# A change to a kernel

A Trainium2 kernel in Tile. Each change is traced through the code before it is run; then its result is given, and at the end why.

## The inputs

From the reference program:

~~~python
D_MODEL = 1024
BATCH = 1
SEQ = 512
DEPTH = 2
D_RNN = 1024
RNN_BLOCKS = 16
RNN_BLOCK = D_RNN // RNN_BLOCKS
CONV_WIDTH = 4
LRU_C = 8.0
N_HEADS = 16
QK_NOPE = 64
QK_ROPE = 32
V_HEAD = 64
Q_LORA = 384
KV_LORA = 256
ROPE_THETA = 10000.0
Q_BLOCK = 128
D_MIX = N_HEADS * V_HEAD
IN_WIDTH = 2 * D_RNN + Q_LORA + KV_LORA + QK_ROPE + 2 * D_MIX
D_FF = 3 * D_MODEL
FFN_CONV_WIDTH = 3
ALPHA = (2 * DEPTH) ** 0.25
BETA = (8 * DEPTH) ** -0.25
EPS = 1e-6
NEG_INF = -1e30
HY_WIDTH = D_MODEL // 4
HY_GROUPS = 4
ATT_WIDTH = D_MODEL // 2
ATT_HEADS = 4
ATT_HEAD_DIM = ATT_WIDTH // (2 * ATT_HEADS)
POOL_WINDOWS = (2, 4, 8, 16)
POOL_WIDTH = D_MODEL - HY_WIDTH - ATT_WIDTH
POOL_GROUP = POOL_WIDTH // len(POOL_WINDOWS)
IN_WIDTH_2 = 3 * HY_WIDTH + 3 * ATT_WIDTH + POOL_WIDTH
ROPE_THETA_2 = 500000.0
ROPE_DIM = ATT_HEAD_DIM // 4
HY_EMB = 33
HY_BANDS = (HY_EMB - 1) // 2
HY_FILTER_HIDDEN = 64
HY_DECAY_TARGET = 1e-2
HY_FAST_DECAY = 0.3
HY_SLOW_DECAY = 1.5
HY_SHIFT = 0.0
def setup_inputs(seed=0):
    out = dict(first_inputs(seed))
    for name, value in second_inputs(seed + 1).items():
        if name != "x":
            out[name + "_2"] = value
    return out
def setup_inputs(seed=0):
    import zlib
    import numpy as np
    out = dict(_drawn_inputs(seed))
    spreads = {}
    factors = {'gx_b': 8.0,
     'ga_b': 27.099,
     'q_norm_g': 8.0,
     'kv_norm_g': 8.0,
     'ffn_conv_b': 3.672,
     'hy_conv_b_2': 3.948,
     'hy_fb1_2': 6.194,
     'hy_freq1_2': 5.392,
     'hy_fb2_2': 4.656,
     'hy_freq2_2': 5.101,
     'att_lq1_2': 7.924,
     'att_lk1_2': 5.522,
     'att_lk2_2': 11.13,
     'att_subln_g_2': 3.466,
     'pool_b_2': 7.706,
     'pool_scale_2': 4.454,
     'moe_bgc_2': 7.952,
     'moe_bgf_2': 25.298,
     'ple_bg_2': 26.165,
     'att_lq2_2': 4.401}
    for name, (base, spread) in spreads.items():
        noise = np.random.default_rng([zlib.crc32(name.encode()), seed]).standard_normal(out[name].shape)
        drawn = base * np.exp(spread * noise) if base else spread * noise
        out[name] = jnp.asarray(drawn.astype(out[name].dtype))
    for name, factor in factors.items():
        out[name] = (out[name] * factor).astype(out[name].dtype)
    return out
~~~

## The kernel

This version passes the check below. Parts that the changes do not touch are left out, as marked.

~~~python
import math
from contextlib import ExitStack
from itertools import chain
import numpy as np
import concourse.bass as bass
import concourse.tile as tile
from concourse import mybir
F32 = mybir.dt.float32
F32R = mybir.dt.float32r
BF16 = mybir.dt.bfloat16
I32 = mybir.dt.int32
AF = mybir.ActivationFunctionType
OP = mybir.AluOpType
AX = mybir.AxisListType
DEPTH = 2
S = 512
D = 1024
P = 128
NT = S // P
# ... lines 20 to 25 left out
        self.parts, self.at, self.n = [], {}, 0
    def add(self, key, a):
        a = np.ascontiguousarray(a)
        self.at[key] = (self.n, a.shape[1])
# ... lines 30 to 32 left out
        return np.ascontiguousarray(np.concatenate(self.parts, axis=1))
def fold(v):
    return np.asarray(v).reshape(-1, P).T
def mtile(w, cols):
    a = w[:, cols]
    k, m = a.shape
    return a.reshape(k // P, P, m).transpose(1, 0, 2).reshape(P, -1)
def lay_out(i):
    A = {}
# ... lines 42 to 46 left out
    win, gates, uq, uk, uv, wup = [], [], [], [], [], []
# ... lines 48 to 51 left out
    for l in range(DEPTH):
# ... lines 53 to 56 left out
        t += [mtile(w, o_kr + np.tile(pe, 4))]
        for m in range(8):
            t += [mtile(w, o + P * m + r) for o in (o_x, o_g, o_a, o_b)]
        win.append(np.stack(t))
        gt = np.zeros((8, P, 2 * P), np.float32)
# ... lines 62 to 65 left out
        gates.append(gt)
        w = g["w_uq"][l]
        t = []
        for m in range(8):
            a, b = 2 * m * 96, (2 * m + 1) * 96
            ev = mtile(w, a + np.concatenate([nope, 64 + pe, 64 + sw]))
            od = mtile(w, b + np.concatenate([64 + pe, 64 + sw, nope]))
            t.append(np.concatenate([ev, od], axis=1))
        uq.append(np.stack(t))
        w = g["w_ukv"][l]
        t = []
        for m in range(8):
            t.append(mtile(w, np.concatenate([2 * m * P + nope, (2 * m + 1) * P + nope])))
        uk.append(np.stack(t).reshape(2, 4, P, 256).transpose(0, 2, 1, 3).reshape(2, P, 1024))
        vc = np.concatenate([h * P + 64 + nope for h in range(16)])
        uv.append(w[:, vc].reshape(2, P, 1024))
        w = g["w_up"][l]
        t = []
        for m in range(24):
            t += [mtile(w, P * m + r), mtile(w, 3072 + P * m + r)]
        wup.append(np.stack(t))
    A["w_in"], A["w_gate"], A["w_uq"], A["w_uk"], A["w_uv"] = map(np.stack, (win, gates, uq, uk, uv))
    A["w_out"] = g["w_out"].reshape(DEPTH, 8, P, D)
    A["w_up"] = np.stack(wup)
    A["w_down"] = g["w_down"].reshape(DEPTH, 24, P, D)
    A["ln"] = np.stack([np.stack([g[n][l] for n in ("ln1_g", "ln1_b", "ln2_g", "ln2_b")])
                        for l in range(DEPTH)]).reshape(DEPTH * 4, 1, D)
    V = Cols()
# ... lines 94 to 109 left out
    lay_out2(g, A, V)
    A["vec"] = V.array()
    A["ident"] = np.eye(P, dtype=np.float32)
    A["mask"] = np.where(rr[:, None] >= rr[None, :], 0.0, NEG).astype(np.float32)
    return A, V.at
# ... lines 115 to 121 stand in the diff
        for h in range(4):
            t += [mtile(w, 1280 + P * h + r), mtile(w, 768 + P * h + r)]
# ... lines 124 to 140 stand in the diff
    pw = np.zeros((DEPTH, P, 2, P), f4)
    for l in range(DEPTH):
        for j in range(4):
            t, o = divmod(j, 2)
            pw[l, 64 * o:64 * o + 64, t, 64 * o:64 * o + 64] = g["pool_w_2"][l, j]
# ... lines 146 to 154 stand in the diff
    f2 = np.zeros((P, P), f4)
    f3 = np.zeros((DEPTH, P, 512), f4)
    for l in range(DEPTH):
        c = slice(64 * l, 64 * l + 64)
        f1[:33, c] = g["hy_fw1_2"][l]
        f2[c, c] = g["hy_fw2_2"][l]
        f3[l, c] = g["hy_fw3_2"][l]
    A["fw1"], A["fw2"], A["fw3"] = f1, f2, f3
    for n in ("hy_fb1_2", "hy_freq1_2", "hy_fb2_2", "hy_freq2_2"):
        V.add(n, g[n].reshape(P, 1))
    for l in range(DEPTH):
# ... lines 166 to 170 left out
        V.add(("pb", l), fold(g["pool_b_2"][l].reshape(-1)))
        V.add(("psc", l), fold(g["pool_scale_2"][l]))
    t = np.linspace(0.0, 1.0, S, dtype=f4)[:, None]
    wpos = (f4(2.0 * math.pi) * np.arange(S, dtype=f4)[:, None] / f4(S)).astype(f4)
    bands = np.linspace(1e-4, 15, 16, dtype=f4)[None, :]
    z = np.concatenate([t, np.cos(wpos * bands), -np.sin(wpos * bands)], axis=-1).astype(f4)
    zT = np.zeros((P, S), f4)
    zT[:33] = z.T
    A["zT"] = zT
    de = np.linspace(math.log(1e-2) / 1.5, math.log(1e-2) / 0.3, 256, dtype=f4)[None, :]
    wd = np.exp(-t * np.abs(de)).astype(f4)
    wb = wd.copy()
    wb[0] = 0.0
    A["wind"] = np.concatenate([wd, wb], axis=1).reshape(4, P, 512)
# ... lines 185 to 189 left out
    a = np.stack([C, Sn]).reshape(2, 4, P, 4, P)
    A["dft"] = a.transpose(3, 2, 1, 0, 4).reshape(4, P, 1024).astype(f4)
    cf = np.full(S, 2.0 / 1024)
    cf[0] = 1.0 / 1024
    IC, IS = np.cos(ph).T * cf[:, None], np.sin(ph).T * cf[:, None]
    IS[0] = alt / 1024
    A["idft"] = np.concatenate([IC, IS], axis=1).reshape(4, P, 1024).astype(f4)
    Z = np.zeros((4, P, P), f4)
    Z[:, :, 0] = alt.reshape(4, P)
    A["alt"] = Z.transpose(1, 0, 2).reshape(P, 512)
    inv = np.power(f4(500000.0), -np.arange(0, 16, 2, dtype=f4) / f4(16)).astype(f4)
    ang = np.arange(S, dtype=f4)[:, None] * inv[None, :]
    C2, S2 = np.ones((P, S), f4), np.zeros((P, S), f4)
    for o in (0, 64):
        C2[o:o + 16] = np.tile(np.cos(ang).T, (2, 1))
        S2[o:o + 8] = -np.sin(ang).T
        S2[o + 8:o + 16] = np.sin(ang).T
    A["C2"], A["S2"] = C2, S2
    pos = np.arange(S)
    rc = np.ones((2, P, S), f4)
    for j, w in enumerate((2, 4, 8, 16)):
        lo, hi = np.clip(pos - w // 2, 0, S - 1), np.clip(pos + w // 2 - 1, 0, S - 1)
        rc[j // 2, 64 * (j % 2):64 * (j % 2) + 64] = (f4(1.0) / (hi - lo + 1).astype(f4))[None, :]
    A["rcnt"] = rc
    A["upper"] = (r[:, None] < r[None, :]).astype(f4)
    io = np.zeros((P, 32 + P), f4)
    for q in range(8):
        io[:, 2 * q:2 * q + 2] = np.stack([r + 1, 0 * r + P * (q % 4)], 1)
    io[:, 16:16 + P] = np.arange(P)
    io[:, 16 + P:] = np.where(np.arange(16) < NS, 2.0 * S, P)
    A["iota"] = io
NE = 18
NS = 3
SLOT = list(range(15)) + [14, 15, 15]
XH = 5
AHEAD = 5
# ... lines 226 to 231 stand in the diff
WORK = "cwtpsbf"
MIX_LO = "q2", "q3", "k2", "k3", "p0", "p1", "x00", "x01"
MIX_SEQ = "k1 q1 a0 k2 b0 q2 a1 k3 b1 q3 a2 p0 b2 a3 p1 b3 x0 x1".split()
MIX_ORDER = (2, 3, 4, 6, 7, 0, 1, 5)
class Stream:
    def __init__(self, k, tag, width, raw, bufs, ahead, pool):
        self.pool = pool
        self.k, self.tag, self.width = k, tag, width
        self.nraw, self.bufs, self.ahead = raw, bufs, ahead
        self.items, self.index = [], {}
# ... lines 242 to 248 left out
        self.raw, self.parts, self.live = {}, {}, 0
        self.lo_engine = lambda n: "gpsimd" if self.items[n][0][0] in ("uq", "uk") else "vector"
    def plan(self, key, ap):
        self.index[key] = len(self.items)
        self.items.append((key, ap))
    def load(self, upto):
        nc = self.k.nc
        while self.dma_at < min(upto, self.end()):
# ... lines 257 to 259 left out
            if self.loads[0] < self.nraw or not self.more():
                kind = 0
                raw = self.pool.tile([P, self.width], F32, name=f"raw{self.tag}", tag=f"raw{self.tag}", bufs=self.nraw)
                raw = [raw[:, :n]]
            elif self.extra is not None and self.loads[1] < XRAW:
                kind = 1
                raw = [self.extra.tile([P, self.width], F32, name="rawx", tag="rawx", bufs=XRAW)[:, :n]]
# ... lines 267 to 283 left out
    def split(self):
# ... lines 285 to 287 left out
        hi = self.pool.tile([P, self.width], F32R, name=f"hi{self.tag}", tag=f"hi{self.tag}", bufs=self.bufs)
# ... lines 289 to 307 left out
    def pump(self, at):
        if self.stop is not None:
            at = min(at, self.stop)
        while self.split_at < min(at, self.end()) and self.live < self.bufs:
            self.split()
    def get(self, key):
        n = self.index[key]
        self.pump(n + 1 + self.ahead)
        if n not in self.parts:
            raise RuntimeError(f"no buffer for {key}")
        return self.parts[n]
    def done(self, key):
        del self.parts[self.index[key]]
        self.live -= 1
def run_all(gen):
    for _ in gen:
        pass
class Kern:
    def __init__(self, ctx, tc, a, at, out):
        self.ctx, self.tc, self.nc, self.a, self.at, self.out = ctx, tc, tc.nc, a, at, out
        self.const = ctx.enter_context(tc.tile_pool(name="const", bufs=1))
        self.wpool = ctx.enter_context(tc.tile_pool(name="wp", bufs=1))
        self.ps = ctx.enter_context(tc.tile_pool(name="ps", bufs=8, space=bass.MemoryType.PSUM))
        self.dram = ctx.enter_context(tc.tile_pool(name="dram", bufs=1, space=bass.MemoryType.DRAM))
        ctx.enter_context(tc.manual_schedule())
        self.bpool = ctx.enter_context(tc.tile_pool(name="bp", bufs=1))
        self.W = Stream(self, "w", 1024, 3, 6, 2, self.wpool)
    def k2(self, dt=F32, name="k2"):
        return self.pool.tile([P, 512], dt, name=name, tag="k2", bufs=self.nk2)
    def b16(self, dt, shape, name="b16"):
        return self.bpool.tile([P] + shape, dt, name=name, tag="b16", bufs=3)
    def bank(self, name="bank"):
        return self.ps.tile([P, 512], F32, name=name, tag="bank", bufs=8)
# ... lines 341 to 349 left out
    def mm3(self, out, lhs, rhs, start, stop):
        mm = self.nc.tensor.matmul
        mm(out, lhsT=lhs[0], rhs=rhs[0], start=start, stop=False)
        mm(out, lhsT=lhs[0], rhs=rhs[1], start=False, stop=False)
        mm(out, lhsT=lhs[1], rhs=rhs[0], start=False, stop=stop)
# ... lines 355 to 380 left out
    def plan(self):
        a, W = self.a, self.W
        for l in range(DEPTH):
            names = ["kv0", "kv1", "q0", "q1", "q2", "kr"] + [f"{c}{m}" for m in range(8) for c in "xgab"]
            for j, n in enumerate(names):
                W.plan(("in", l, n), a["w_in"][l, j])
                if l == 0 and n in ("g1", "g2", "g3", "g4"):
                    q = int(n[1]) - 1
                    W.plan(("dft0", q), a["dft"][q])
            for j in range(2):
                W.plan(("uv", l, j), a["w_uv"][l, j])
            for m in range(8):
                if m % 4 == 0:
                    W.plan(("uk", l, m // 4), a["w_uk"][l, m // 4])
                W.plan(("uq", l, m), a["w_uq"][l, m])
            for j in range(8):
                W.plan(("out", l, j), a["w_out"][l, j])
            for half in range(2):
                for j in range(12):
                    for c in range(2):
                        W.plan(("up", l, 12 * half + j, c), a["w_up"][l, 2 * (12 * half + j) + c])
                for j in range(12):
                    W.plan(("down", l, 12 * half + j), a["w_down"][l, 12 * half + j])
    def constants(self):
# ... lines 405 to 407 left out
        self.ident = c.tile([P, P], F32, name="ident")
# ... lines 409 to 456 left out
        nc.gpsimd.dma_start(pos, bass.AP(tensor=p.tensor, offset=p.offset, ap=[[0, P], [1, S]]))
# ... lines 458 to 484 left out
        g = pool.tile([P, D], F32, name="lng", tag="lng", bufs=2)
# ... lines 486 to 505 left out
    def ln_post(self, t, xt, x):
        nc = self.nc
        for q in range(2):
            pt = self.bank("tp")
            for j in range(4):
                nc.tensor.transpose(pt[:, P * j:P * j + P], x[:, P * (4 * q + j):P * (4 * q + j) + P], self.ident)
            dst = [y[:, 4 * q:4 * q + 4, P * t:P * t + P] for y in xt]
            src = pt.rearrange("p (a b) -> p a b", a=4)
            nc.scalar.copy(dst[0], src)
            nc.vector.tensor_tensor(dst[1], src, dst[0].bitcast(F32), op=OP.subtract)
    def gemm_a(self, out, w, xt, nk=8, m0=0, stride=P, cols=slice(0, S)):
        for k in range(nk):
            o = m0 + k * stride
            self.mm3(out[:, cols], [y[:, o:o + P] for y in w], [y[:, k, cols] for y in xt], k == 0, k == nk - 1)
# ... lines 520 to 536 left out
    def gemm_b_ln(self, keys, lhs, banks, first, resid, x, xt, gb, eps, tail=4, after=lambda t: None, late=()):
# ... lines 538 to 563 left out
    def block1_layer(self, l, xt, x_src):
        nc, W, G = self.nc, self.W, self.G
# ... lines 566 to 638 left out
        def lru(m):
# ... lines 640 to 650 left out
            gb = tile_of(f"g{m}")
# ... lines 652 to 692 left out
        wv = [W.get(("uv", l, j)) for j in range(2)]
# ... lines 694 to 714 left out
        fp = self.tc.tile_pool(name="ffn", bufs=1)
        self.fctx = ExitStack()
        fp = self.fctx.enter_context(fp)
        gb = self.ln_load(4 * l, fp)
# ... lines 719 to 722 left out
        xt = [self.b16(F32R, [8, S], f"xt{s_}") for s_ in range(2)]
# ... lines 724 to 727 left out
        def between(h, j):
            if h == 0 and j == 1:
                self.ln_post(2, xt, x[2])
            if h == 0 and j == 3:
                self.ln_post(3, xt, x[3])
# ... lines 733 to 760 left out
        with self.fctx:
# ... lines 762 to 770 left out
            gb = self.ln_load(4 * l + 2, fp)
            if l + 1 == DEPTH:
                gb = gb + self.ln_load2(0, fp, 2)
# ... lines 774 to 781 left out
    def attention(self, l, ap, kvT, qT, kt, vt, ysum, thb, nope_rows):
        nc, W = self.nc, self.W
# ... lines 784 to 787 left out
        pt = [ap.tile([P, 1408], F32R, name=n) for n in ("pth", "ptl")]
# ... lines 789 to 859 left out
        def trans(h):
            p, _ = Pm.pop(h)
# ... lines 862 to 896 left out
        def merge(m):
            zz = z.pop(m)
            hi, lo = self.k2(F32R, "mgh"), self.k2(F32R, "mgl")
            nc.scalar.activation(hi, zz, AF.Copy, scale=0.5)
# ... lines 901 to 905 left out
        for h in range(NH + 2):
            kb = None
            for c in ORDER:
# ... lines 909 to 915 left out
                elif c == "A" and h < NH:
# ... lines 917 to 931 left out
                elif c == "T" and 1 <= h <= NH:
# ... lines 933 to 936 left out
    def plan2(self):
        a, W = self.a, self.W
        for l in range(DEPTH):
            def tiles(*names):
                order = ["v0", "v1", "x10", "x11", "k0", "q0", "k1", "q1", "k2", "q2", "k3", "q3", "x00", "x01", "p0", "p1"]
                for n in names:
                    W.plan(("in2", l, n), a["w_in2"][l, order.index(n)])
            tiles("v0", "v1", "x10", "x11", "k0", "q0")
            for j in range(4):
                W.plan(("wv2", l, j), a["w_v2"][l, j])
            for name in MIX_SEQ:
                c, j = name[0], int(name[1])
                if c in "ab":
                    n = {"a": "dft", "b": "idft"}[c]
                    W.plan((n, l, j), a[n][j])
                else:
# ... lines 953 to 963 stand in the diff
            for e in range(NE + 1):
                if e in LOOP_PLE:
                    ple(LOOP_PLE[e])
                for n, b, m in (("e13", e, 4), ("e2", e - 1, 2)):
                    if 0 <= b < NE and (n, SLOT[b]) not in seen:
                        seen.add((n, SLOT[b]))
                        for j in range(m):
                            W.plan((n, l, m * SLOT[b] + j), a["w_" + n][l, m * b + j] if b < NS else None)
            ple(3)
# ... lines 973 to 991 left out
    def filters(self, fp):
# ... lines 993 to 1004 left out
        for n, (w, fb, fr) in enumerate(((f1, "hy_fb1_2", "hy_freq1_2"), (f2, "hy_fb2_2", "hy_freq2_2"))):
# ... lines 1006 to 1052 left out
        for n in range(4):
            w = self.W.get(("dft0", n))
            bc = self.bank("kc")
            for t in range(4):
                o = 2 * t * P
                self.mm3(bc, [y[:, o:o + P] for y in w], [y[:, t] for y in hp], t == 0, t == 3)
# ... lines 1059 to 1064 left out
            kt = [self.k2(name="kt") for _ in range(DEPTH)]
            for l in range(DEPTH):
                c = slice(256 * l, 256 * l + 256)
                nc.scalar.copy(kt[l][:, 0:256], bc[:, c])
# ... lines 1069 to 1078 left out
            for t in range(4):
                o = (2 * t + 1) * P
                self.mm3(bs, [y[:, o:o + P] for y in w], [y[t] for y in hm], t == 0, t == 3)
            self.W.done(("dft0", n))
            for l in range(DEPTH):
                c = slice(256 * l, 256 * l + 256)
                nc.scalar.copy(kt[l][:, 256:512], bs[:, c])
# ... lines 1086 to 1090 left out
            if n == 0:
# ... lines 1092 to 1099 left out
                nc.gpsimd.tensor_tensor(self.hsc, self.hsc, self.eps[:, 2:3].to_broadcast([P, 4]), op=OP.pow)
# ... lines 1101 to 1104 left out
    def constants2(self):
# ... lines 1106 to 1109 left out
        q.dma_start(self.S2, a["S2"])
        lm = self.k2(name="lm")
        ap = a["lam"]
        q.dma_start(lm, bass.AP(tensor=ap.tensor, offset=ap.offset, ap=[[0, P], [1, 512]]))
        self.iota = c.tile([P, a["iota"].shape[1]], F32, name="iota")
# ... lines 1115 to 1123 stand in the diff
        self.lam = c.tile([P, 8], F32, name="lamc")
        self.sg = c.tile([P, DEPTH], F32, name="sgc")
        def rest():
            nc.vector.tensor_copy(self.upper, up[:, :P])
            nc.vector.memset(self.onesb, 1.0)
            nc.scalar.copy(self.onesr, self.ones)
            v = lm.rearrange("p (l s n d) -> p l s n d", l=2, s=2, n=2)
            pr = self.k2(name="lmp")
            pv = pr[:, :256].rearrange("p (l n d) -> p l n d", l=2, n=2)
            nc.vector.tensor_tensor(pv, v[:, :, 0], v[:, :, 1], op=OP.mult)
            lam = self.lam
            nc.vector.tensor_reduce(lam[:, 0:4], pr[:, :256].rearrange("p (a d) -> p a d", a=4), axis=AX.X, op=OP.add)
# ... lines 1136 to 1142 left out
    def row_load(self, r, t):
        a = self.a["rows2"]
        self.nc.sync.dma_start(t, bass.AP(tensor=a.tensor, offset=a.offset + r * D, ap=[[0, P], [1, D]]))
    def ln_load2(self, row, pool, nb=1):
        g = pool.tile([P, D], F32, name="lng", tag="lng", bufs=2)
        b = pool.tile([P, D], F32, name="lnb", tag="lnb", bufs=nb)
        self.row_load(row, g)
        self.row_load(row + 1, b)
        return g, b
    def block2_mixer(self, l, xt, banks4):
        nc, W = self.nc, self.W
        pre = dict(zip(["v0", "v1", "x10", "x11"], banks4))
        mix = [None] * 8
        def tile_of(n):
            if n in pre:
                return pre.pop(n)
            w = W.get(("in2", l, n))
            b = self.bank("in2")
            self.gemm_a(b, w, xt)
            W.done(("in2", l, n))
            return b
        def conv3(b, j, name):
            y = self.k2(name=name)
            nc.scalar.activation(y, b, AF.Identity, bias=self.v(("hb", l), j), scale=self.v(("hw", l, 1), j))
# ... lines 1167 to 1170 left out
        for j in range(2):
# ... lines 1172 to 1174 left out
            vx.append(y)
# ... lines 1176 to 1186 left out
        half = [slice(0, 64), slice(64, 128)]
# ... lines 1188 to 1225 left out
        wv = [W.get(("wv2", l, j)) for j in range(4)]
# ... lines 1227 to 1360 left out
        def pv(h):
# ... lines 1362 to 1365 left out
            nc.scalar.copy(o, b)
# ... lines 1367 to 1369 left out
            nc.gpsimd.tensor_tensor(e, e, self.eps[:, 1:2].to_broadcast([P, 4]), op=OP.mult)
# ... lines 1371 to 1374 left out
        def norm_end(h):
# ... lines 1376 to 1378 left out
            mix[MIX_ORDER.index(2 + h)] = (self.k2(F32R, "mxh"), self.k2(F32R, "mxl"))
            self.split(*mix[MIX_ORDER.index(2 + h)], o)
        front, back = {}, {}
        def at(n, key, f, arg, g=None):
            front[n] = key, f, arg
            if g is not None:
                back.setdefault(n + 1, []).append((g, arg))
                if g is pool_sums:
                    back.setdefault(n + 3, []).append((pool_mid, arg))
        kinds = {"k": (ktile, kback), "q": (qtile, qback), "a": (fta, ftback), "b": (ftb, None), "p": (pool_tile, pool_sums),
                 "x": (hy_end, None)}
        for n, name in enumerate(MIX_SEQ):
            c, j = name[0], int(name[1])
            key = {"a": ("dft", l, j), "b": ("idft", l, j), "x": ("in2", l, f"x0{j}")}.get(c, ("in2", l, name))
            at(n, key, kinds[c][0], j, kinds[c][1])
        back.setdefault(17, []).append((pool_end, 0))
# ... lines 1395 to 1398 left out
        for n in range(19):
            for o in WORK:
                if o == "c" and 0 <= n - 1 < 16:
                    combine(n - 1)
                if o == "w" and n in front:
                    W.get(front[n][0])
# ... lines 1405 to 1410 left out
                if o == "b":
                    for f, arg in back.get(n, []):
# ... lines 1413 to 1416 left out
    def block2_layer(self, l, x, xt, banks4):
        nc, W = self.nc, self.W
        W.lo_engine = lambda n: "gpsimd" if W.items[n][0][0] == "dft" or W.items[n][0][-1] in MIX_LO else "vector"
        with self.tc.tile_pool(name="att2", bufs=1) as self.ap:
            mix, late = self.block2_mixer(l, xt, banks4)
# ... lines 1422 to 1440 stand in the diff
            banks = [[self.bank("acc") for _ in range(2)] for _ in range(NT - 1)]
            def resid(t, c, b):
                nc.vector.scalar_tensor_tensor(x[t][:, c], x[t][:, c], ALPHA, b, op0=OP.mult, op1=OP.add)
            pT = [self.k2(F32R, "pTh") for _ in range(2)], [self.k2(F32R, "pTl") for _ in range(2)]
            def p_split():
                for k in range(2):
                    nc.scalar.mul(pT[0][k], praw[k], 0.5)
                    nc.vector.scalar_tensor_tensor(pT[1][k], praw[k], 0.5, pT[0][k].bitcast(F32),
                                                   op0=OP.mult, op1=OP.subtract)
                nc.scalar.copy(pbg[0:1], brow[0:1])
                nc.scalar.copy(blo[32:33], brow[32:33])
                nc.vector.tensor_tensor(pbg[32:33], brow[32:33], blo[32:33].bitcast(F32), op=OP.subtract)
            late[LP] = (lambda f: lambda: (f(), p_split()))(late[LP])
            self.gemm_b_ln([("out2", l, j) for j in order], mix, banks, True, resid, x, xt, gb, 1, late=late,
                           after=lambda t: nc.gpsimd.dma_start(self.hrow[P * t:P * t + P, :], x[t]))
            xt = self.moe(l, mp, xall, x, xt, pT, pbg, gb)
        return x, xt
# ... lines 1458 to 1499 stand in the diff
            else:
                eng.tensor_scalar(x[t], x[t], ALPHA, None, op0=OP.mult)
            nc.gpsimd.dma_start(self.yg[P * t:P * t + P, :], x[t])
# ... lines 1503 to 1523 stand in the diff
        W.ahead = 2
        gi, tab = next(route)
        X, XT, A2, AT = {}, {}, {}, {}
        def gather(y, row):
            nc.gpsimd.memset(y, 0.0)
            nc.gpsimd.indirect_dma_start(
                out=y, out_offset=None, in_=self.hrow, in_offset=bass.IndirectOffsetOnAxis(ap=row, axis=0),
                bounds_check=S - 1, oob_is_err=False)
        def load(e, row=None):
            X[e] = mp.tile([P, D], F32, name="xe", tag="t4", bufs=4)
            gather(X[e], gi[:, e:e + 1] if row is None else row)
        def store(e, y, row=None):
            nc.gpsimd.indirect_dma_start(
                out=self.yg, out_offset=bass.IndirectOffsetOnAxis(ap=gi[:, e:e + 1] if row is None else row, axis=0),
# ... lines 1538 to 1540 left out
        W.pump(W.index["e13", l, 2] + 1)
        mid = [ple_mid(*p) for p in pe]
        next(route)
# ... lines 1544 to 1546 left out
        def xtrans(e):
            xx = X.pop(e)
            XT[e] = [], []
            for q in range(2):
                b = self.bank("xT")
                for j in range(4):
                    k = 4 * q + j
                    nc.tensor.transpose(b[:, P * j:P * j + P], xx[:, P * k:P * k + P], self.ident)
                hi, lo = self.k2(F32R, "xeh"), self.k2(F32R, "xel")
                self.split(hi, lo, b)
                XT[e][0].append(hi)
                XT[e][1].append(lo)
        def g1(e, wget, wdone, mid=lambda: None):
            b = self.bank("g1")
            for k in range(8):
# ... lines 1562 to 1565 left out
                self.mm3(b, [XT[e][s_][k // 4][:, o:o + P] for s_ in range(2)], w, k == 0, k == 7)
# ... lines 1567 to 1572 left out
        def atrans(e):
            t = A2.pop(e)
            b = self.bank("aTe")
            for j in range(2):
                nc.tensor.transpose(b[:, P * j:P * j + P], t[:, 256 + P * j:256 + P * j + P], self.ident)
# ... lines 1578 to 1580 left out
        def g2(e, wget, row=None, w=None):
# ... lines 1582 to 1584 left out
            for h in range(2):
                b = self.bank("g2")
                for k in range(2):
                    self.mm3(b, [s_[:, P * k:P * k + P] for s_ in a_], wget(k, h), k == 0, k == 1)
# ... lines 1589 to 1592 left out
        def w13(b):
            def get(k):
                o = 512 * (k % 2)
                return [y[:, o:o + 512] for y in W.get(("e13", l, 4 * SLOT[b] + k // 2))]
            def done(k):
                if k % 2 and leaves(b):
                    W.done(("e13", l, 4 * SLOT[b] + k // 2))
                    W.pump(W.split_at + (b >= SLOT[-1]))
            return get, done
        def w2(b):
            return lambda k, h: [y[:, 512 * h:512 * h + 512] for y in W.get(("e2", l, 2 * SLOT[b] + k))]
        def define(s_):
            ex = nc.sync.value_load(tab[0:1, 8 + s_:9 + s_], min_val=0, max_val=15)
            for n, w, m in (("e13", a["w_e13"], 4), ("e2", a["w_e2"], 2)):
                for j in range(m):
                    src = w[l, bass.ds(ex * m + j, 1)].rearrange("a p f -> (a p) f")
                    W.items[W.index[n, l, m * s_ + j]] = ((n, l, m * s_ + j), src)
            W.fence = W.index["e13", l, 4 * s_ + 4] if s_ < 15 else W.stop + (3 if l + 1 < DEPTH else 0)
        for s_ in range(NS, AHEAD):
            define(s_)
        pe.append(ple_pe(1, 1))
        xtrans(0)
        ple_add(*ple_mid(*pe[3]))
        for e in range(NE + 1):
# ... lines 1617 to 1620 left out
            if e in LOOP_PLE:
                for pr in range(2):
                    ple_add(*ple_mid(*ple_pe(LOOP_PLE[e], pr)))
# ... lines 1624 to 1629 left out
            if e == 0:
                wpl = next(route)
# ... lines 1632 to 1635 left out
            if e + 1 < NE:
                xtrans(e + 1)
            if e > 0:
                g2(e - 1, w2(e - 1))
                if leaves(e - 1):
# ... lines 1641 to 1647 stand in the diff
        xo = X["o"]
        with tc.If(nb > 0):
            with tc.For_i(0, nb, 1) as i:
                ex = nc.sync.value_load(tab[0:1, bass.ds(i + 1, 1)], min_val=0, max_val=15)
                row = mp.tile([P, 2], I32, name="rowo", tag="rowo", bufs=1)
                nc.vector.tensor_copy(row[:, 0:1], gi[:, bass.ds(i + NE + 1, 1)])
                nc.vector.tensor_copy(row[:, 1:2], gi[:, bass.ds(i + NE, 1)])
                wrow = mp.tile([P, 1], F32, name="wrowo", tag="wrowo", bufs=1)
                nc.vector.tensor_copy(wrow, wpl[:, bass.ds(i + NE, 1)])
# ... lines 1657 to 1660 left out
                for j in range(6):
                    pool, tag, n = ((mp, "rawx", XRAW), (mp, "t4", 4))[j % 3 // 2]
                    raw = pool.tile([P, D], F32, name="wo", tag=tag, bufs=n)
                    src = a["w_e13"][l, bass.ds(ex * 4 + j, 1)] if j < 4 else a["w_e2"][l, bass.ds(ex * 2 + j - 4, 1)]
                    nc.sync.dma_start(raw, src.rearrange("a p f -> (a p) f"))
                    if j < 3:
                        w = [self.wpool.tile([P, D], F32R, name=n_, tag=n_, bufs=6) for n_ in ("hiw", "low")]
# ... lines 1668 to 1673 left out
                    part.append(w)
# ... lines 1675 to 1677 left out
        W.fence = W.stop = None
        last = l + 1 == DEPTH
        def norm(t):
            self.ln_pre(x[t], gb, 1)
            if last:
                nc.sync.dma_start(self.out[P * t:P * t + P, :], x[t])
            else:
                nc.gpsimd.dma_start(self.xspill[P * t:P * t + P, :], x[t])
        for t in range(NT):
# ... lines 1687 to 1707 stand in the diff
            tail(t)
            if t == 1 and not last:
                W.pump(W.index[keys[3]] + 1)
                self.ln_post(0, xt, x[0])
                self.ln_post(1, xt, x[1])
        W.ahead = 2
# ... lines 1714 to 1716 left out
    def route(self, l, mp, lb):
        nc = self.nc
        V = nc.vector
        cnt = [0]
        def T(*shape, dt=F32):
            cnt[0] += 1
            n = int(np.prod(shape))
            t = mp.tile([P, n], dt, name=f"rt{cnt[0]}", tag=f"rt{cnt[0]}", bufs=1)
            names = "abcd"[:len(shape)]
# ... lines 1726 to 1739 stand in the diff
        def first_max(v, m):
            ge, ix, oh = T(NT, 4), T(NT), T(NT, 4)
            V.tensor_tensor(ge, v, b4(m), op=OP.is_ge)
            V.scalar_tensor_tensor(ge, ge, -8.0, i4b, op0=OP.mult, op1=OP.add)
            V.tensor_reduce(ix, ge, axis=AX.X, op=OP.min)
            V.tensor_tensor(oh, i4, b4(ix), op=OP.is_equal)
            return oh
        def softmax(v):
            m, d, s_ = T(NT), T(NT, 4), T(NT)
            V.tensor_reduce(m, v, axis=AX.X, op=OP.max)
            V.tensor_tensor(d, v, b4(m), op=OP.subtract)
            nc.scalar.activation(d, d, AF.Exp)
            V.tensor_reduce(s_, d, axis=AX.X, op=OP.add)
# ... lines 1753 to 1755 left out
        pg = softmax(L[:, :, 0:4])
        gw = T(NT)
        V.tensor_reduce(gw, pg, axis=AX.X, op=OP.max)
        G = first_max(pg, gw)
        fl = L[:, :, 4:20].rearrange("p t (g j) -> p t g j", g=4)
        pr = T(NT, 4, 4)
        gb = G[:, :, :, None].to_broadcast([P, NT, 4, 4])
        V.tensor_tensor(pr, fl, gb, op=OP.mult)
        fs = T(NT, 4)
        V.tensor_reduce(fs, pr.rearrange("p t g j -> p t j g"), axis=AX.X, op=OP.add)
        pf = softmax(fs)
        wt = T(8)
        w1, w2 = wt[:, 0:4], wt[:, 4:8]
        V.tensor_reduce(w1, pf, axis=AX.X, op=OP.max)
        H1 = first_max(pf, w1)
        V.scalar_tensor_tensor(pf, H1, -2.0, pf, op0=OP.mult, op1=OP.add)
        V.tensor_reduce(w2, pf, axis=AX.X, op=OP.max)
        H2 = first_max(pf, w2)
        O = T(2, NT, 16)
        for c, H in enumerate((H1, H2)):
            V.tensor_tensor(O[:, c].rearrange("p t (g j) -> p t g j", g=4), gb,
                            H[:, :, None, :].to_broadcast([P, NT, 4, 4]), op=OP.mult)
        sm = T(NT)
        Ob = T(NT, 16, dt=BF16)
        V.tensor_tensor(Ob, O[:, 0], O[:, 1], op=OP.add)
        V.tensor_tensor(sm, w1, w2, op=OP.add)
# ... lines 1782 to 1791 left out
        R = T(NT * 16 + 16)
# ... lines 1793 to 1799 left out
        V.tensor_scalar(more, tot, 128.0, None, op0=OP.is_gt)
        V.tensor_tensor_scan(c, self.onesb[:, 0:16], ov, 0.0, op0=OP.mult, op1=OP.add)
        V.scalar_tensor_tensor(more, tot, 256.0, more, op0=OP.is_gt, op1=OP.add)
        V.scalar_tensor_tensor(ab, c, 2.0, ov, op0=OP.is_le, op1=OP.mult)
        V.scalar_tensor_tensor(more, tot, 384.0, more, op0=OP.is_gt, op1=OP.add)
        V.scalar_tensor_tensor(nt, c, 2.0, no16, op0=OP.min, op1=OP.subtract)
        V.tensor_tensor(nb, more, ab, op=OP.subtract)
        y1 = T(1)
        V.tensor_scalar(y1, c[:, 15:16], 2.0, -15.0, op0=OP.min, op1=OP.add)
        V.scalar_tensor_tensor(y, c, 2.0, nt, op0=OP.min, op1=OP.add)
        V.tensor_tensor_scan(pb, self.onesb[:, 0:16], nb, 0.0, op0=OP.mult, op1=OP.add)
        V.scalar_tensor_tensor(y, y, y1, ab, op0=OP.subtract, op1=OP.mult)
        slot = T(16)
        V.tensor_tensor(slot, y, nt, op=OP.subtract)
# ... lines 1814 to 1832 left out
        V.scalar_tensor_tensor(pos, slot, 15.0, slot, op0=OP.is_ge, op1=OP.add)
        u, z = T(16), T(16)
        V.scalar_tensor_tensor(u, pb, NE - 1.0, nb, op0=OP.add, op1=OP.subtract)
        V.tensor_tensor(u, u, pos, op=OP.subtract)
        V.tensor_tensor(z, ab, u, op=OP.mult)
        V.scalar_tensor_tensor(d1, u, 1.0, z, op0=OP.add, op1=OP.subtract)
        V.scalar_tensor_tensor(d2, z, 1.0, ab, op0=OP.add, op1=OP.subtract)
# ... lines 1840 to 1854 left out
        V.tensor_reduce(nf, far, axis=AX.X, op=OP.add)
# ... lines 1856 to 1862 left out
        NB = NE + 8
# ... lines 1864 to 1889 left out
        V.tensor_tensor(tk, tk, no, op=OP.add)
# ... lines 1891 to 1902 left out
        wp = T(NB)
        V.tensor_reduce(wp, bq[:, :3 * NB].rearrange("p (v b) -> p b v", v=3), axis=AX.X, op=OP.add)
        yield wp
    def scratch(self):
        self.hrow = self.dram.tile([S, D], F32, name="hrow")
        self.yg = self.dram.tile([S, D], F32, name="yg")
# ... lines 1909 to 1940 left out
        xt = xt0
# ... lines 1942 to 1953 left out
        x, xt = self.state
# ... lines 1955 to 1960 left out
    def tail_between(self, x, xt):
        def between(h, j):
            if h == 0 and j == 1:
                self.ln_post(2, xt, x[2])
            if h == 0 and j == 3:
                self.ln_post(3, xt, x[3])
# ... lines 1967 to 1970 left out
def kernel(**inputs):
    import concourse.bacc as bacc
    from concourse.bass_utils import run_bass_kernel_spmd
    arrays, at = lay_out(inputs)
# ... lines 1975 to 1983 left out
~~~

## The check

Each version is built for the chip and then run in the instruction-level simulator with its race detector on. The run must end, and the outputs must be finite and agree with the reference within bounds. A version can fail by a data race, a semaphore race, a deadlock, NaN or inf, wrong values, a read of memory that it has not written, or a refusal by the build. The simulator fills memory that was never written with NaN and refuses most reads of bytes that still belong to an earlier tile. Tile gives a tile its slot at its first write; tiles of one tag take their slots in the order in which the code first writes them, while other ready work may be reordered; a deadlock over slots is found when the kernel is built.

## Change 1, to the kernel above

~~~diff
--- before.py
+++ after.py
@@ -115,7 +115,7 @@
 def lay_out2(g, A, V):
     f4 = np.float32
     r = np.arange(P)
-    win, wv, router, e13, ple, plp = [], [], [], [], [], []
+    win, wv, e13, ple, ple3, plp = [], [], [], [], [], []
     for l in range(DEPTH):
         w = g["w_in_2"][l]
         t = [mtile(w, o + r) for o in (512, 640, 256, 384)]
@@ -124,17 +124,19 @@
         t += [mtile(w, o + r) for o in (0, 128, 2304, 2432)]
         win.append(np.stack(t))
         wv.append(w[:, 1792:2304].reshape(4, 2, P, 512).transpose(0, 2, 1, 3).reshape(4, P, 1024))
-        rt = np.zeros((D, P), f4)
-        rt[:, 0:4] = g["moe_wgc_2"][l]
-        rt[:, 4:20] = g["moe_wgf_2"][l]
-        router.append(mtile(rt, r))
         w = np.concatenate([g["moe_w1_2"][l], g["moe_w3_2"][l]], axis=-1)
         e13.append(w.reshape(16, 4, 2, P, 512).transpose(0, 1, 3, 2, 4).reshape(64, P, 1024))
-        w = g["ple_wg_2"][l].reshape(2, 4, P, 4, 256)
-        ple.append(w.transpose(3, 0, 2, 1, 4).reshape(8, P, 1024))
-        w = g["ple_wp_2"][l].reshape(2, P, 2, 2, 256)
-        plp.append(w.transpose(2, 3, 1, 0, 4).reshape(4, P, 512))
-    A["w_in2"], A["w_v2"], A["w_rt"], A["w_e13"], A["w_pg"], A["w_pp"] = map(np.stack, (win, wv, router, e13, ple, plp))
+        w = np.concatenate([g["moe_wgc_2"][l], g["moe_wgf_2"][l], g["ple_wg_2"][l]], axis=1)
+        ple.append(w[:, :768].reshape(2, 4, P, 3, 256).transpose(3, 0, 2, 1, 4).reshape(6, P, 1024))
+        t = np.zeros((9, P, 276), f4)
+        t[:8] = w[:, 768:].reshape(8, P, 276)
+        ple3.append(t.reshape(3, 3, P, 276).transpose(0, 2, 1, 3).reshape(3, P, 828))
+        w = g["ple_wp_2"][l].reshape(2, P, D)
+        t = np.zeros((4, P, 552), f4)
+        for q in range(4):
+            t[q, :, :2 * GW[q]] = w[:, :, GC[q]:GC[q] + GW[q]].transpose(1, 0, 2).reshape(P, -1)
+        plp.append(t)
+    A["w_in2"], A["w_v2"], A["w_e13"], A["w_pg"], A["w_pg3"], A["w_pp"] = map(np.stack, (win, wv, e13, ple, ple3, plp))
     A["w_e2"] = g["moe_w2_2"].reshape(DEPTH, 32, P, D)
     A["w_out2"] = g["w_out_2"].reshape(DEPTH, 8, P, D)
     A["pT"] = np.stack([g["p_2"][l, 0].T.reshape(2, P, S).transpose(1, 0, 2).reshape(P, 2 * S) for l in range(DEPTH)])
@@ -146,9 +148,9 @@
     A["pool_w"] = pw.reshape(DEPTH, P, 2 * P)
     rows = [g["ln0_g_2"], g["ln0_b_2"]]
     for l in range(DEPTH):
-        rows += [g[n][l] for n in ("ln1_g_2", "ln1_b_2", "ln2_g_2", "ln2_b_2", "ple_bg_2")]
+        rows += [g[n][l] for n in ("ln1_g_2", "ln1_b_2", "ln2_g_2", "ln2_b_2")]
     A["rows2"] = np.stack(rows)
-    A["rt_b"] = np.stack([np.concatenate([g["moe_bgc_2"][l], g["moe_bgf_2"][l]]) for l in range(DEPTH)])
+    A["pl_b"] = np.stack([np.concatenate([g[n][l] for n in ("moe_bgc_2", "moe_bgf_2", "ple_bg_2")]) for l in range(DEPTH)])
     A["lam"] = np.stack([np.concatenate([g[n][l] for n in ("att_lq1_2", "att_lq2_2", "att_lk1_2", "att_lk2_2")])
                          for l in range(DEPTH)]).reshape(1, DEPTH * 256)
     f1 = np.zeros((P, P), f4)
@@ -226,6 +228,9 @@
 XRAW = 2
 HOFF = 11
 LOOP_PLE = {8: 2}
+NR = 20
+GW = (236, 256, 256, 276)
+GC = (0, 236, 492, 748)
 ORDER = "ZQqABSNPKTtM"
 LP = 3
 NE2 = 9
@@ -953,11 +958,13 @@
                     tiles(f"x0{j}" if c == "x" else name)
             for j in MIX_ORDER:
                 W.plan(("out2", l, j), a["w_out2"][l, j])
-            W.plan(("rt", l), a["w_rt"][l])
             def ple(q):
-                W.plan(("pp", l, q), a["w_pp"][l, q])
-                for j in range(2):
-                    W.plan(("pg", l, 2 * q + j), a["w_pg"][l, 2 * q + j])
+                if q:
+                    W.plan(("pp", l, q), a["w_pp"][l, q][:, :2 * GW[q]])
+                for j in range(2 if q < 3 else 3):
+                    W.plan(("pg", l, q, j), a["w_pg"][l, 2 * q + j] if q < 3 else a["w_pg3"][l, j][:, :276 * (3 - j // 2)])
+                if q == 0:
+                    W.plan(("pp", l, q), a["w_pp"][l, q][:, :2 * GW[q]])
             ple(0)
             ple(1)
             seen = set()
@@ -1115,9 +1122,6 @@
         q.dma_start(self.iota, a["iota"])
         up = self.k2(name="upf")
         q.dma_start(up[:, :P], a["upper"])
-        self.rtb = c.tile([P, DEPTH, 20], F32, name="rtb")
-        ap = a["rt_b"]
-        q.dma_start(self.rtb.rearrange("p a b -> p (a b)"), bass.AP(tensor=ap.tensor, offset=ap.offset, ap=[[0, P], [1, 20 * DEPTH]]))
         self.upper = c.tile([P, P], BF16, name="upper")
         self.onesb = c.tile([P, P], BF16, name="onesb")
         self.onesr = c.tile([P, P], F32R, name="onesr")
@@ -1422,19 +1426,18 @@
         order = MIX_ORDER
         with self.tc.tile_pool(name="moe", bufs=1) as mp:
             W.extra = mp
-            gb = self.ln_load2(2 + 5 * l, mp)
+            gb = self.ln_load2(2 + 4 * l, mp)
             xall = self.b16(F32, [NT, D], "x")
             x = [xall[:, t] for t in range(NT)]
             praw = [self.k2(name="pTr") for _ in range(2)]
             for k in range(2):
                 nc.sync.dma_start(praw[k], self.a["pT"][l][:, S * k:S * k + S])
-            pbg = mp.tile([P, D], F32R, name="plebg", tag="lng", bufs=2)
-            brow = mp.tile([P, D], F32, name="plebr", tag="t4", bufs=4)
-            blo = mp.tile([P, D], F32R, name="plebh", tag="t4", bufs=4)
-            rows = self.a["rows2"]
+            pbg = mp.tile([P, NR + D], F32R, name="plebg", tag="lng", bufs=2)
+            brow = mp.tile([P, NR + D], F32, name="plebr", tag="t4", bufs=4)
+            blo = mp.tile([P, NR + D], F32R, name="plebh", tag="t4", bufs=4)
             for p in (0, 32):
-                nc.sync.dma_start(brow[p:p + 1], rows[2 + 5 * l + 4:2 + 5 * l + 5])
-            nc.gpsimd.memset(pbg[0:33].bitcast(F32), 0.0)
+                nc.sync.dma_start(brow[p:p + 1], self.a["pl_b"][l:l + 1])
+            nc.gpsimd.memset(pbg.bitcast(F32), 0.0)
             for t in range(NT):
                 nc.sync.dma_start(x[t], self.xspill[P * t:P * t + P, :])
             xt = [self.b16(F32R, [8, S], f"xt{s_}") for s_ in range(2)]
@@ -1458,42 +1461,46 @@
     def moe(self, l, mp, xall, x, xt, pT, pbg, gb):
         nc, W = self.nc, self.W
         tc = self.tc
-        w = W.get(("rt", l))
-        lb = self.bank("rt")
-        self.gemm_a(lb, w, xt, cols=slice(0, 256))
+        width = [NR + GW[0], *GW[1:]]
+        per = [4, 4, 4, 3]
         def ple_p(o, q, t):
             wp = W.get(("pp", l, q))
             for k in range(2):
-                c = 256 * k
-                self.mm3(o, [y[k][:, P * t:P * t + P] for y in pT], [y[:, c:c + 256] for y in wp], k == 0, k == 1)
+                c = GW[q] * k
+                self.mm3(o, [y[k][:, P * t:P * t + P] for y in pT], [y[:, c:c + GW[q]] for y in wp], k == 0, k == 1)
         def ple_g(o, q, t):
-            wg = [W.get(("pg", l, 2 * q + j)) for j in range(2)]
-            nc.tensor.matmul(o, lhsT=self.onesr[0:33], rhs=pbg[0:33, 256 * q:256 * q + 256], start=True, stop=False)
+            n, at = width[q], 256 * q
+            wg = [W.get(("pg", l, q, j)) for j in range((8 + per[q] - 1) // per[q])]
+            nc.tensor.matmul(o, lhsT=self.onesr, rhs=pbg[:, at:at + n], start=True, stop=False)
             for k in range(8):
-                c = 256 * (k % 4)
-                self.mm3(o, [y[:, k, P * t:P * t + P] for y in xt], [y[:, c:c + 256] for y in wg[k // 4]], False, k == 7)
+                c = n * (k % per[q])
+                self.mm3(o, [y[:, k, P * t:P * t + P] for y in xt], [y[:, c:c + n] for y in wg[k // per[q]]], False, k == 7)
         def ple_done(q):
-            for j in range(2):
-                W.done(("pg", l, 2 * q + j))
+            for j in range((8 + per[q] - 1) // per[q]):
+                W.done(("pg", l, q, j))
         half = [slice(0, 256), slice(256, 512)]
-        def ple_pe(q, pr):
-            bg, bp = self.bank("plg"), self.bank("plp")
+        def ple_bank(q, pr, bg, between=lambda: None):
+            bp = self.bank("plp")
             for s_ in range(2):
                 ple_g(bg[:, half[s_]], q, 2 * pr + s_)
-                ple_p(bp[:, half[s_]], q, 2 * pr + s_)
+            between()
+            for s_ in range(2):
+                ple_p(bp[:, 256 * s_:256 * s_ + GW[q]], q, 2 * pr + s_)
             if pr == 1:
                 W.done(("pp", l, q))
                 ple_done(q)
             return q, pr, bg, bp
+        def ple_pe(q, pr):
+            return ple_bank(q, pr, self.bank("plg"))
         v3 = lambda y: y.rearrange("p (a b) -> p a b", a=2)
         def ple_mid(q, pr, bg, bp):
-            g = self.k2(name="plt")
-            nc.scalar.activation(g, bg, AF.Tanh, scale=0.5)
-            nc.vector.scalar_tensor_tensor(g, g, 1.0, bp, op0=OP.add, op1=OP.mult)
+            g = v3(self.k2(name="plt"))[:, :, 0:GW[q]]
+            nc.scalar.activation(g, v3(bg)[:, :, width[q] - GW[q]:width[q]], AF.Tanh, scale=0.5)
+            nc.vector.scalar_tensor_tensor(g, g, 1.0, v3(bp)[:, :, 0:GW[q]], op0=OP.add, op1=OP.mult)
             return q, pr, g
         def ple_add(q, pr, g):
-            rows = self.yg[2 * P * pr:2 * P * pr + 2 * P, 256 * q:256 * q + 256]
-            nc.gpsimd.dma_start(rows.rearrange("(a p) c -> p a c", a=2), v3(g), accum_op=OP.add)
+            rows = self.yg[2 * P * pr:2 * P * pr + 2 * P, GC[q]:GC[q] + GW[q]]
+            nc.gpsimd.dma_start(rows.rearrange("(a p) c -> p a c", a=2), g, accum_op=OP.add)
         def spill(t, eng):
             if eng is nc.scalar:
                 eng.mul(x[t], x[t], ALPHA)
@@ -1503,21 +1510,18 @@
             W.spots.append(x[t])
         W.halves = XH
         W.spots = list(gb)
-        W.stop = W.index["pg", l, 7] + 1
+        W.stop = W.index["pg", l, 3, 2] + 1
         W.fence = W.index["e13", l, 4 * NS]
         spill(0, nc.gpsimd)
-        pe = [ple_pe(0, 0)]
-        self.ln_post(2, xt, x[2])
+        lb = [self.bank("plg") for _ in range(2)]
+        pe = [ple_bank(0, 0, lb[0], lambda: self.ln_post(2, xt, x[2]))]
         self.ln_post(3, xt, x[3])
-        self.gemm_a(lb, w, xt, cols=slice(256, 512))
-        W.done(("rt", l))
         route = self.route(l, mp, lb)
-        next(route)
+        pe.append(ple_bank(0, 1, lb[1], lambda: next(route)))
         spill(1, nc.scalar)
         spill(2, nc.scalar)
         spill(3, nc.scalar)
-        W.pump(W.index["pg", l, 3] + 1)
-        pe.append(ple_pe(0, 1))
+        W.pump(W.index["pg", l, 1, 1] + 1)
         next(route)
         W.ahead = 0
         pe.append(ple_pe(1, 0))
@@ -1641,7 +1645,7 @@
                     for k in range(2):
                         W.done(("e2", l, 2 * SLOT[e - 1] + k))
         for j in range(2):
-            self.row_load(2 + 5 * l + 2 + j, gb[j])
+            self.row_load(2 + 4 * l + 2 + j, gb[j])
         W.pump(W.stop)
         assert W.loads[1:] == [0, 0, 0]
         nb = nc.values_load(tab[0:1, 0:1], min_val=0, max_val=7)
@@ -1687,21 +1691,25 @@
             nc.sync.dma_start(x[t], self.yg[P * t:P * t + P, :])
         keys = [("in2", l + 1, n) for n in ("v0", "v1", "x10", "x11")]
         W.ahead = 0
-        bp, bg = [[self.bank(n) for _ in range(2)] for n in ("plp", "plg")]
+        n = GW[3]
+        bp, bg = [[self.bank(b)[:, :n] for _ in range(NT)] for b in ("plp", "plg")]
         for t in range(NT):
-            ple_p(bp[t // 2][:, half[t % 2]], 3, t)
+            ple_p(bp[t], 3, t)
         W.done(("pp", l, 3))
+        gate = [None] * NT
+        def gates(t):
+            ple_g(bg[t], 3, t)
+            gate[t] = g = self.k2(name="plt")[:, :n]
+            nc.scalar.activation(g, bg[t], AF.Tanh, scale=0.5)
+            nc.vector.scalar_tensor_tensor(g, g, 1.0, bp[t], op0=OP.add, op1=OP.mult)
         def tail(t):
-            g = self.k2(name="plt")[:, :256]
-            nc.scalar.activation(g, bg[t // 2][:, half[t % 2]], AF.Tanh, scale=0.5)
-            nc.vector.scalar_tensor_tensor(g, g, 1.0, bp[t // 2][:, half[t % 2]], op0=OP.add, op1=OP.mult)
-            nc.vector.tensor_tensor(x[t][:, D - 256:], g, x[t][:, D - 256:], op=OP.add)
+            nc.vector.tensor_tensor(x[t][:, D - n:], gate[t], x[t][:, D - n:], op=OP.add)
             norm(t)
         if not last:
             W.lo_engine = lambda n: "gpsimd"
             W.pump(W.index[keys[2]] + 1)
         for t in range(NT):
-            ple_g(bg[t // 2][:, half[t % 2]], 3, t)
+            gates(t)
         ple_done(3)
         xt = None if last else [self.b16(F32R, [8, S], f"xt{s_}") for s_ in range(2)]
         for t in range(NT):
@@ -1726,14 +1734,9 @@
             if len(shape) == 1:
                 return t
             return t.rearrange(f"p ({' '.join(names)}) -> p {' '.join(names)}", **{names[i]: shape[i] for i in range(len(shape) - 1)})
-        lt = self.k2(name="lt")
-        nc.scalar.copy(lt, lb)
-        pt = self.bank("ltT")
-        for t in range(NT):
-            nc.tensor.transpose(pt[:, P * t:P * t + P], lt[:, P * t:P * t + P], self.ident)
-        L = T(NT, 20)
-        V.tensor_tensor(L, pt.rearrange("p (a b) -> p a b", a=NT)[:, :, 0:20],
-                        self.rtb[:, l:l + 1].to_broadcast([P, NT, 20]), op=OP.add)
+        L = T(NT, NR)
+        for j, b in enumerate(lb):
+            V.tensor_copy(L[:, 2 * j:2 * j + 2], b.rearrange("p (a b) -> p a b", a=2)[:, :, 0:NR])
         i4, i4b = self.iota[:, None, 16:20].to_broadcast([P, NT, 4]), self.iota[:, None, 24:28].to_broadcast([P, NT, 4])
         def b4(v):
             return v[:, :, None].to_broadcast([P, NT, 4])
~~~

### Trace

1. The hunks, in order.
- `lay_out2`: `w_rt` goes. Router and `ple_wg` columns join into 1044 columns, giving `w_pg` [6,P,1024] and `w_pg3` [3,P,828]; `w_pp` becomes [4,P,552].
- `rows2` has 4 rows per layer. `pl_b` is [2,1044].
- New constants `NR`, `GW`, `GC`.
- `plan2`: the key `rt` goes, group 3 has three `pg` items, and `pp` follows `pg` for q=0.
- `constants2`: `rtb` goes.
- `block2_layer`: row index `2+4l`. `pbg` (tag `lng`) and `brow`, `blo` (tag `t4`) widen to 1044. The memset covers 128 partitions.
- `moe` head: `ple_g` contracts over 128 rows, `ple_bank` is new, `ple_mid` and `ple_add` get new slices.
- `W.stop`, banks `lb[0..1]`, and the places of `ln_post(2)` and the first `next(route)`.
- `row_load` index.
- Tail: eight banks and four `gate` tiles (tag `k2`).
- `route`: `L` is copied from `lb`; `lt` and `ltT` go.

2. Do weight columns, bias and destination agree? Joined column c ≥ 20 is ple column c−20. Group 0 is 0..255 (router 0..19, ple 0..235). Group 1 is 256..511 (ple 236..491), group 2 is 512..767 (ple 492..747), group 3 is 768..1043 (ple 748..1023). These starts are `GC = (0, 236, 492, 748)`. The bias slice `pbg[:, at:at + n]` with `at = 256 * q` and `width` = 256, 256, 256, 276 ends at 1044, the tile's width. In the tail `D - n` = 748 = `GC[3]`.

3. Do the k-tiles index correctly? `transpose(3, 0, 2, 1, 4)` gives item 2q+j holding k = 4j..4j+3 at 256 columns each, read at `c = 256*(k%4)` from `wg[k//4]`. For q=3, (8+2)//3 = 3 items of widths 828, 828, 552. k=0 reads item 0 at 0..275, k=5 item 1 at 552..827, k=7 item 2 at 276..551. The last read ends exactly at the loaded 552. `pp` is loaded to `2*GW[q]` and read at `GW[q]*k`, ending at 472, 512 or 552.

4. `rows2` holds ln0 in rows 0,1 and four rows per layer after. For l=1, `2+4l` = 6,7 is ln1 and `2+4l+2+j` = 8,9 is ln2, the last of ten rows.

5. The bias matmul now reads `pbg` on all 128 partitions. `nc.gpsimd.memset(pbg.bitcast(F32), 0.0)` writes all of them, and `p_split` then writes rows 0 and 32 at full width from `brow`, loaded on those two rows. `onesr` is written whole by `nc.scalar.copy(self.onesr, self.ones)`. The sum is hi + lo of the bias, so the router bias that `rtb` supplied arrives through this matmul, unscaled, because `scale=0.5` applies only in the Tanh.

6. Two groups in one bank. The Trainium skill, "PSUM — Partial Sum Buffer", states that a starting matmul clears the written-bits of its whole bank but not the data, and that matmuls complete in program order. In `ple_bank` the group on `half[0]` ends at `k == 7` before the group on `half[1]` starts, and nothing adds to `half[0]` later. `bp` behaves alike at offsets 0 and 256. The widest output is 276 fp32, under the 512 of a bank, and q=3 has a bank per t.

7. Are unwritten PSUM bytes read? For q=0, `bp` is written at 0..235 and 256..491, and `v3(bp)[:, :, 0:236]` reads just those. `bg` is written over both halves; the Tanh reads 20..255 of each. `g` is written on 0..235 per half and `ple_add` sends that same view. The accumulating DMAs of `ple_add` stay on GpSimd and hit disjoint rows or columns of `yg`.

8. Order of `xt` and `lb`. `ple_bank(0, 0)` reads tokens t=0,1. `ln_post(2)` runs in its `between`, `ln_post(3)` right after, and `ple_bank(0, 1)` reads t=2,3 after both. `route` is a generator, so its copies are traced at the first `next(route)`, which follows both `ple_g` calls on `lb[1]`. `L[:, 2j+s]` receives token tile 2j+s with tokens on partitions, since `xt` is `lhsT`. Each copy has one PSUM input on VectorE. The later ScalarE read of the same bank tile is ordered by Tile's bank tracking.

9. Bank count. Until `mid`, `lb[0]`, `lb[1]`, two `bp` and the two banks of `ple_pe(1, 0)` are held: six, as the three `pe` pairs were before. In the tail four `bp` are written, then `bg[t]`; `gates(t)` frees a pair each. The peak is eight of eight, and `ln_post` needs a bank only after the gates.

10. Stream accounting, `bufs` = 6. At the head, `get(pg,0,0)` with `ahead` 2 asks for pg00, pg01, pp0; `get(pp,0)` reaches pg10: five live. After `pr == 1` three are done, and the pump to pg11 leaves three. In the tail pp3 is done, three `pg` stay, and `W.pump(W.index[keys[2]] + 1)` adds v0, v1, x10: six, which `self.live < self.bufs` still admits.

11. The overflow loop shares these tags. `W.pump(W.stop)` before `tc.If` now leaves four parts in `hiw`/`low` (pp3, pg30, pg31, pg32) instead of three, all read only after the loop. Inside, `if j < 3` takes three more tiles of each tag: 4 + 3 = 7 against `bufs=6`. Does j=2 wait for ever? j=0 and j=1 take the two free slots. j=2 needs j=0 released. j=0 holds `e13` part 0, which `w13`'s pattern (`k // 2`) reads at k=0,1 of `g1`. Those matmuls need part 0 and the transposed tokens only, not part 2. The tag order j=0,1,2 is kept, and other ready work may run ahead of the blocked write. So the matmuls run, the slot frees and j=2 proceeds. The raw tiles form no cycle either: j=3 and j=4 reuse `rawx` after j=0 and j=1 are split. Lines 1657–1660, 1668–1673 and 1675–1677, which place the consumers, are left out.

12. Space. `lng` and `t4` slots grow from 4096 to 4176 bytes before padding, six slots, about half a KiB; `rtb` returns 160 bytes. The total cannot be formed. Four `gate` tiles are live together in `k2`; `nk2` is left out, and each is freed by `tail(t)`, which needs no further `k2` tile in the printed lines. How `load` treats widths 472, 552 and 828 in its other kinds is in lines 267–283, left out; the printed kinds slice `[:, :n]`.

13. Weighing. Indices, bias, accumulation groups and reads close on printed lines. The riskiest new access is the 128-row read of `pbg`, closed by the full memset. The riskiest resource is the seventh `hiw`/`low` tile in the overflow loop; it is a possible slot deadlock at build, but the printed dependencies show no cycle, since part 0 is released by matmuls that do not need part 2. A refusal for space ranks below it. The version is expected to pass.

Verdict before the run: it passes the check (chance of passing: 64 in 100).

### Result

The version deadlocked.

~~~text
DeadlockException: Deadlock detected!
Tile hiw_18693 (needed by I-18642, BassTileConditionalBlock from kernel.py::1653) is waiting for a slot of tag 'hiw' (without tag= or offset=, a tile's tag is its name) of pool 'wp' (bufs=6); only 4 of that tag's slots are held (by hiw_18546, hiw_18558, hiw_18616, hiw_18622), but this control-flow block can't start until as many are free as its body uses.
If the tiles on a line above must be live at the same time, raise bufs= for their tag or give some of them another tag.
  line 1983, in kernel: with tile.TileContext(nc) as tc:
~~~

## Trying a fix

Step 11 has the count. `hiw_18693` is asked for by block I-18642, which cannot start until three `hiw` slots are free; the four held tiles leave two. Its argument about release inside the body therefore does not apply. `("pg", l, 3, 2)` must be split after the loop.

~~~diff
--- before.py
+++ after.py
@@ -1511,5 +1511,5 @@
         W.halves = XH
         W.spots = list(gb)
-        W.stop = W.index["pg", l, 3, 2] + 1
+        W.stop = W.index["pg", l, 3, 2]
         W.fence = W.index["e13", l, 4 * NS]
         spill(0, nc.gpsimd)
~~~

`W.pump(W.stop)` now leaves `pp3`, `pg30` and `pg31`; three more make six for `hiw` and `low`. The fence still admits three loads past the stop in layer 0, none in layer 1. After the loop the pump or `get` splits `pg32`, within six. The risk is the left-out `load`, which must keep loads past the stop in `raww` for the assert, and space or a second fault hidden so far. Chance of passing: 77 in 100.

The patched version passed the check.

The run confirms that three parts held across the loop fit; the patched version was not run on a chip. The patch cures the fault for the check: the split of `("pg", l, 3, 2)` really moves behind the block. It gives up having that part ready before the loop. The forecast's reliance on the left-out `load` was named as a risk, and the assert held. More `bufs` for `hiw` and `low` is another place, at a cost in space.

## Why change 1 failed

The deciding rule comes from the message: for a tag whose slots held at entry belong to tiles the body does not use, as `hiw` here, a control-flow block starts only when as many slots of the tag are free as its body uses. The parts held at entry are read and freed in the tail, which `tc.manual_schedule()` keeps behind the block, so neither can go first. Before the change group 3 had two `pg` items, so with `pp` three slots were held and three were free.

On a chip. The build stops while the instructions are being ordered, so no program exists and nothing reaches a chip.

The trace in hindsight. Step 11 found the place and the count, then closed it wrongly: "So the matmuls run, the slot frees and j=2 proceeds." It treated the `tc.If` body as straight-line code, which may start with two free slots and gain the third from a release inside it. The argument also rested on consumers that the step itself called left out. The printed code gave the sign: before the change the sum was 3 + 3 = 6, exactly `bufs=6`, so no slot was spare. Step 13 named this the riskiest resource, repeated the false closure ("part 0 is released by matmuls that do not need part 2") and forecast a pass. The patched version restores that sum.

To carry over. When a change adds a tile that stays live across a `tc.If` or dynamic loop, count per tag the slots held at entry by tiles that the body does not use plus the slots the body uses, and compare with `bufs`. A body can reuse its own slots (four `rawx` tiles share `XRAW` = 2 in the passing kernel), but the three `hiw` tiles here needed three. A sum that equalled `bufs` before the change has no room for one more.
